# A change to a kernel

A Trainium2 kernel in raw Bass. Each change is traced through the code before it is run; then its result is given, and at the end why.

## The inputs

From the reference program:

~~~python
D_MODEL = 1024
BATCH = 1
SEQ = 512
DEPTH = 1
N_MEM = 256
A_HEADS = 8
HEAD_DIM = 64
A_WIDTH = A_HEADS * HEAD_DIM
IDX_HEADS = 4
IDX_DIM = 64
TOPK_MAX = 256
Q_BLOCK = 128
B_GROUPS = 8
B_WIDTH = D_MODEL - A_WIDTH
CONV_B_WIDTH = 31
MIX_WIDTH = A_WIDTH + B_WIDTH
ROPE_THETA = 500000.0
ROT_DIM = HEAD_DIM // 4
CROSS_HEADS = 4
CROSS_HEAD_DIM = D_MODEL // CROSS_HEADS
D_FF = 2816
FFN_CONV_WIDTH = 3
EPS = 1e-6
IN_SPLITS = (A_WIDTH, HEAD_DIM, HEAD_DIM, IDX_HEADS * IDX_DIM, IDX_DIM, IDX_HEADS, 2 * B_WIDTH)
IN_COLS = sum(IN_SPLITS)
CHUNK = 64
MIX_WIDTH_2 = D_MODEL
LRU_WIDTH = MIX_WIDTH_2 // 2
ATT_WIDTH = MIX_WIDTH_2 - LRU_WIDTH
LRU_BLOCKS = 8
LRU_BLOCK_W = LRU_WIDTH // LRU_BLOCKS
CONV_W = 4
LRU_C = 8.0
ATT_HEADS = 8
ATT_HEAD_DIM = ATT_WIDTH // ATT_HEADS
D_FF_2 = -(-8 * D_MODEL // (3 * 256)) * 256
IN_COLS_2 = 2 * LRU_WIDTH + 3 * ATT_WIDTH
_drawn_inputs = setup_inputs
def setup_inputs(seed=0):
    out = dict(first_inputs(seed))
    for name, value in second_inputs(seed + 1).items():
        if name != "x":
            out[name + "_2"] = value
    return out
def setup_inputs(seed=0):
    import zlib
    import numpy as np
    out = dict(_drawn_inputs(seed))
    spreads = {}
    factors = {'norm_mix_g': 2.844,
     'ln_b_g': 3.506,
     'ln_b_b': 3.075,
     'norm_cross_g': 8.0,
     'norm_mem_g': 8.0,
     'norm_ffn_g': 3.397,
     'ffn_conv_b': 4.715,
     'b_rg_2': 50.956,
     'b_ig_2': 27.656}
    for name, (base, spread) in spreads.items():
        noise = np.random.default_rng([zlib.crc32(name.encode()), seed]).standard_normal(out[name].shape)
        drawn = base * np.exp(spread * noise) if base else spread * noise
        out[name] = __import__('jax').numpy.asarray(drawn.astype(out[name].dtype))
    for name, factor in factors.items():
        out[name] = (out[name] * factor).astype(out[name].dtype)
    return out
~~~

## The kernel

This version passes the check below. Parts that the changes do not touch are left out, as marked.

~~~python
import numpy as np
import concourse.bass as bass
from concourse import mybir
from contextlib import ExitStack
F32 = mybir.dt.float32
F32R = mybir.dt.float32r
I32 = mybir.dt.int32
ALU = mybir.AluOpType
ACT = mybir.ActivationFunctionType
P = 128
T = 512
QB = T // P
D = 1024
KB = D // P
F = 2816
FB = F // P
FH = FB // 2
HALF = 64
A_HEADS = 8
IDX_HEADS = 4
TOPK = 128
MB = 256 // P
X_HEADS = 4
X_KB = 256 // P
TAPS = 31
TAPS_FFN = 3
TAPS_LRU = 4
EPS = 1e-6
NEG = -1e30
CHOSEN = -3e38
ROUND = 1.5 * 2.0 ** 23
TWO_PI = (6.28125, 0.0019350051879882812, 3.0199159819567e-07)
GEMMS = (("in", 16), ("kc", 8), ("vc", 8), ("out", 8), ("qc", 8), ("oc", 8), ("ffn", 2 * FB),
         ("down", 16), ("in2", 20), ("out2", 8), ("ffn2", 2 * FB), ("down2", 16))
CHUNK, TILE = {}, {}
_c = _t = 0
for _name, _n in GEMMS:
    CHUNK[_name], TILE[_name] = _c, _t
    _c += _n
    _t += _n // 2 if _name.startswith("down") or _name == "vc" else _n
CHUNKS, TILES = _c, _t
PARAMS = (("g_mix", KB), ("g_cross", KB), ("g_mem", KB), ("g_ffn", KB), ("g_final", KB),
          ("g_mix2", KB), ("g_ffn2", KB), ("g_final2", KB), ("ln_g", 4), ("ln_b", 4),
          ("g_lru", 4), ("g_att", 4), ("conv_w", 4 * TAPS), ("conv_b", 4), ("fconv_w", FB * TAPS_FFN),
          ("fconv_b", FB), ("lconv_w", 4 * TAPS_LRU), ("lconv_b", 4), ("b_rg", 4), ("b_ig", 4),
          ("lam", 4), ("freq", 1))
PCOL = {}
# ... lines 48 to 51 left out
PCOLS = _p
class Steps:
    def __init__(self, eng, sem):
        self.eng, self.sem, self.at = eng, sem, 0
    def step(self, ins):
        ins.then_inc(self.sem, 1)
        self.at = self.at + 1
    def settle(self, lag=0):
        self.eng.wait_ge(self.sem, self.at - lag)
    def then(self, ins):
        self.step(ins)
        self.settle()
    def run(self, first, end, each, body):
        start = self.at
        with self.eng.Fori(first, end) as i:
            self.at = start + (i - first) * each
            body(i)
        self.at = start + (end - first) * each
def build(nc, w8, w11, x, mem, positions, params, blockdiag, out):
    ctx = ExitStack()
    with ctx:
        def sb(name, shape, dt=F32, where=ctx):
            return where.enter_context(nc.sbuf_tensor(name, shape, dt))
        def sem(name):
            return ctx.enter_context(nc.semaphore(name))
# ... lines 77 to 90 left out
        before = sb("before", [P, P])
# ... lines 92 to 95 left out
        def col(name, n=0, width=1):
            c = PCOL[name]
            return par[:, c + n:c + n + width]
        def dcol(name, n):
            return par[:, bass.ds(PCOL[name] + n, 1)]
# ... lines 101 to 138 left out
        s1b = ExitStack()
        glu = sb("glu", [P, 4, TAPS + 1 + T], where=s1b)
        gate = sb("gate", [P, 4, T], where=s1b)
        conv = sb("conv", [P, 4, T], where=s1b)
# ... lines 143 to 190 left out
        acc = ctx.enter_context(nc.psum_tensor("acc", [P, 2, T], F32))
        aux = [ctx.enter_context(nc.psum_tensor(f"aux{i}", [P, T], F32)) for i in range(6)]
# ... lines 193 to 277 left out
        v2_out = sem("v2_out")
        v2_clear = sem("v2_clear")
        sticks = sem("sticks")
        breaks = sem("breaks")
        taken = sem("taken")
        takenT = sem("takenT")
        takenT_ready = sem("takenT_ready")
        stick_heads = sem("stick_heads")
        att_out = sem("att_out")
        out_scaled = sem("out_scaled")
        outT_done = sem("outT_done")
        outT_out = sem("outT_out")
        out_sums = sem("out_sums")
        out_ready = sem("out_ready")
        stored = sem("stored")
        OP = {"x": 0, "mem": 8, "a": 16, "out": 20, "oc": 28, "wo": 36, "h": 44,
              "down": 66, "ylru": 74, "yatt": 78, "out2": 82, "h2": 90}
        SQ = {"out": 0, "wo": 8, "down": 16, "ylru": 32, "yatt": 36, "out2": 40, "down2": 48}
        RT = {"out": 0, "wo": 1, "down": 2, "ylru": 4, "yatt": 5, "out2": 6, "down2": 7}
        DSA = [(qb, h) for qb in range(QB) for h in range(A_HEADS)]
        CROSS = [(h, qb) for h in range(X_HEADS) for qb in range(QB)]
        STICK = [(p, qb, sub) for p in range(4) for qb in range(QB) for sub in range(2)]
        CONV = [(n, k) for n in range(3) for k in range(TAPS)]
        CONV_STEPS = 24
        LN_MEAN, LN_VAR, LN_OUT, LN_LOW = 26, 28, 30, 31
        OUT_FIRST = 32
        DSA_STEPS = len(DSA) + 5
        def taps_before(step):
            return min(4 * min(step, CONV_STEPS) if step < CONV_STEPS else len(CONV), len(CONV))
        def turn_step(qb):
            return min(A_HEADS * qb + 11, DSA_STEPS - 2)
        def turns_before(j):
            return sum(turn_step(qb) < j + 2 for qb in range(QB))
        def prob_bank(j):
            return aux[2 + (j + turns_before(j)) % 2]
        def turn_bank(qb):
            return aux[2 + (min(turn_step(qb) - 1, len(DSA)) + qb) % 2]
        PROBT_USES = sorted([(j + 2, 0, j) for j in range(len(DSA))]
                            + [(turn_step(qb), 1, qb) for qb in range(QB)])
        def products_before(step):
            return min(step + 1 if step <= 2 * KB else
                       2 * KB + 1 + (step - 2 * KB) * (TAPS - 2 * KB - 1) // (CONV_STEPS - 2 * KB), TAPS)
        CROSS_PLAN = [("query", 0, 0, 8), ("query", 1, 0, 4), ("factor", 0), ("query", 1, 4, 8)]
        for n in range(2, KB):
            for half in range(2):
                step = 2 * (n - 2) + half
                CROSS_PLAN += [("query", n, 4 * half, 4 * half + 3), ("step", step),
                               ("query", n, 4 * half + 3, 4 * half + 4)]
        CROSS_PLAN.append(CROSS_PLAN.pop(-2))
        for step, piece in enumerate(((0, 0, 2), (0, 2, 4), (1, 0, 2), (1, 2, 4), (0, 4, 5), (0, 5, 6),
                                      (1, 4, 5), (1, 5, 6), ()), 12):
            if step < 20:
                CROSS_PLAN += [("step", step)]
            if piece:
                CROSS_PLAN += [("first", *piece)]
        CROSS_PLAN += [("first", 0, 6, 8), ("first", 1, 6, 8)]
        REC_PLAN = []
        def piece(n, k):
            return [("tile", n, 2 * k, 2 * k + 2)]
        for j in range(4):
            steps = [[("step", 8 * (j - 1) + i)] if j else [] for i in range(8)]
            V, Q, K = ([piece(6 + 3 * j + i, k) for k in range(4)] for i in range(3))
# ... lines 340 to 351 left out
        G, H = ([piece(n, k) for k in range(4)] for n in (18, 19))
# ... lines 353 to 363 left out
        SQUARES = [item for item in REC_PLAN if item[0] in ("square", "att_square")]
        def squares_before(*item):
            return SQ["ylru"] + SQUARES.index(item)
        SPREAD = 4
        INDEX = [(qb, h) for qb in range(1, QB) for h in range(IDX_HEADS)]
        def w8_chunk(c):
            return w8[bass.ds(c, 1)].rearrange("a p n -> (a p) n")
        def w_of(step):
            return (DSA[step][0] + 1) * P
# ... lines 373 to 375 left out
            def load(m, s, src, cols):
                sp.wait_ge(weight_low, 2 * m + s - 1)
                sp.dma_start(weights_raw[:, s, 0:cols], src).then_inc(chunk_landed[s], 16)
# ... lines 379 to 403 left out
        def _(pool):
            made = [0]
            def then(ins):
                made[0] += 1
                ins.then_inc(consts_ready, 1)
                pool.wait_ge(consts_ready, made[0])
# ... lines 410 to 431 left out
            then(g.affine_select(out=notbefore[:], in_=notbefore[:], compare_op=ALU.is_gt, fill=1.0,
                                 base=0, pattern=[[-1, P]], channel_multiplier=1))
            def low(m, s, cols):
                pool.wait_ge(weight_high, 2 * m + s + 1)
                g.tensor_tensor(weights_low[:, s, 0:cols], weights_raw[:, s, 0:cols],
                                weights_high[:, s, 0:cols].bitcast(F32), ALU.subtract
                                ).then_inc(weight_low, 1)
            def lows(first, end, cols):
                with pool.Fori(first // 2, end // 2) as m:
                    for s in range(2):
                        low(m, s, cols)
            def conv_tap(k):
                pool.wait_ge(products, k + 1)
                if k > 1:
                    pool.wait_ge(last_conv_steps, k - 1)
                g.tensor_tensor(conv[:, 3], conv[:, 3], product[:, k % 2], ALU.add
                                ).then_inc(last_conv_steps, 1)
            def scale_glu(i):
                n, s = i // 2, i % 2
                pool.wait_ge(tile_out[s], TILE["in"] // 2 + 4 + n + 1)
                t = gate[:, n] if s else glu[:, n, TAPS - 1:TAPS - 1 + T]
                g.tensor_tensor(t, t, row_factor[:], ALU.mult).then_inc(glu_scaled, 1)
            glu_tile = CHUNK["in"] + 8
            lows(0, glu_tile + 2, KB * P)
            for i in range(8):
                low((glu_tile + 2 + i) // 2, i % 2, KB * P)
                scale_glu(i)
            for c in range(CHUNK["kc"] + 2, CHUNK["out"] + 2):
                low(c // 2, c % 2, KB * P)
                conv_tap(c - CHUNK["kc"] - 1)
            for k in range(CHUNK["out"] - CHUNK["kc"] + 1, TAPS):
                conv_tap(k)
            for first, end, cols in ((CHUNK["out"] + 2, CHUNK["down"], KB * P),
                                     (CHUNK["down"], CHUNK["in2"], FH * P),
                                     (CHUNK["in2"], CHUNK["down2"], KB * P),
                                     (CHUNK["down2"], CHUNKS, FH * P)):
                lows(first, end, cols)
        NCONST = 16
        @block.scalar
        def _(act):
            a = nc.scalar
            own = Steps(act, act_steps)
            act.dma_start(par[:, 0:PCOLS], params).then_inc(params_in, 16)
            act.dma_start(sine[:].bitcast(I32), positions.partition_broadcast(P)).then_inc(positions_in, 16)
            def high(m, s, cols=KB * P):
                act.wait_ge(chunk_landed[s], 16 * (m + 1))
                act.wait_ge(chunk_done, 2 * m + s - 1)
                a.copy(weights_high[:, s, 0:cols], weights_raw[:, s, 0:cols]).then_inc(weight_high, 1)
            def high_next(m, s, cols=KB * P):
                high(m + 1, s, cols)
            def tile_done(m, s):
                act.wait_ge(chunk_done, 2 * m + s + 1)
            def first_high(s):
                act.wait_ge(chunk_landed[s], 16)
                a.copy(weights_high[:, s, 0:KB * P], weights_raw[:, s, 0:KB * P]).then_inc(weight_high, 1)
            first_high(0)
            act.wait_ge(params_in, 16)
            for k in range(KB):
                act.wait_ge(xT_done, k + 1)
# ... lines 491 to 495 left out
            def row_roots(first, end):
                for tt in range(first, end):
                    act.wait_ge(x_in[tt], 16)
                    own.step(a.activation(xn_tok[:, tt], x_tok[:, tt], ACT.Square,
                                          accum_out=tok_sum[:, tt:tt + 1]))
                own.settle()
                a.activation(tok_root[:, first:end], tok_sum[:, first:end], ACT.Sqrt, scale=1.0 / D,
                             bias=eps).then_inc(token_root, 1)
            def first_out(n, dst):
                high_next(n // 2, n % 2)
                tile_done(n // 2, n % 2)
                a.copy(dst, acc[:, n % 2]).then_inc(tile_out[n % 2], 1)
# ... lines 508 to 526 left out
            a.mul(wi[:], aux[5][:].rearrange("p (b f) -> p b f", f=P)[:, :, HALF:HALF + IDX_HEADS],
                  IDX_HEADS ** -0.5).then_inc(v_out, 1)
            for n, (qb, h) in enumerate(INDEX):
                act.wait_ge(index_logits, n + 1)
                if n >= 2:
# ... lines 532 to 542 left out
            def glu_sigmoid(n):
                act.wait_ge(glu_scaled, 2 * n + 2)
                a.activation(gate[:, n], gate[:, n], ACT.Sigmoid).then_inc(glu_gate, 1)
            for n in range(4):
                m = 4 + n
                high_next(m, 0)
                tile_done(m, 0)
                a.copy(glu[:, n, TAPS - 1:TAPS - 1 + T], acc[:, 0]).then_inc(tile_out[0], 1)
                high_next(m, 1)
                tile_done(m, 1)
# ... lines 553 to 555 left out
            glu_sigmoid(3)
            def kc_tile(n):
                m, s = CHUNK["kc"] // 2 + n // 2, n % 2
                high_next(m, s)
                a.copy(kcT[:, n], acc[:, s, 0:MB * P]).then_inc(tile_out[s], 1)
            def vc_tile(n):
                m, s = CHUNK["vc"] // 2 + n // 2, n % 2
                high_next(m, s)
                if n % 4 == 3:
                    for b in range(MB):
                        act.wait_ge(chunk_done, CHUNK["vc"] + n + 1)
                        a.copy(vc[:, b, n // 4 * T:(n // 4 + 1) * T], acc[:, b]).then_inc(tile_out[b], 1)
            def conv_product(k):
                src, weight = glu[:, 3, k:k + T], col("conv_w", 3 * TAPS + k)
                if k == 0:
                    act.wait_ge(glu_ready, 1)
                    ins = a.activation(conv[:, 3], src, ACT.Identity, scale=weight, bias=col("conv_b", 3))
                else:
                    if k >= 3:
                        act.wait_ge(last_conv_steps, k - 2)
                    ins = a.activation(product[:, k % 2], src, ACT.Copy, scale=weight)
                ins.then_inc(products, 1)
            conv_product(0)
            for step in range(DSA_STEPS):
                if step < len(DSA):
                    w = w_of(step)
                    act.wait_ge(logits_masked, step + 1)
                    qb, h = DSA[step]
                    if step >= 3:
                        act.wait_ge(probT_done, step - 2)
                    if h == 0 and qb >= 2:
                        act.wait_ge(att_scaled, qb - 1)
                    a.activation(prob[:, step % 3, 0:w], masked[:, step % 2, 0:w], ACT.Exp, scale=-1.0,
                                 bias=least[:, step % 2:step % 2 + 1],
                                 accum_out=head_total[qb % 2][:, h:h + 1]).then_inc(prob_raw, 1)
                j = step - 2
                if 0 <= j < len(DSA):
                    w = w_of(j)
                    act.wait_ge(probT_done, j + 1)
                    if j >= 2:
                        act.wait_ge(heads_done, j - 1)
                    a.copy(probT[:, j % 2, 0:w], prob_bank(j)[:, 0:w]).then_inc(probT_ready, 1)
                if step < KB:
                    kc_tile(step)
                elif step < 2 * KB:
                    vc_tile(step - KB)
                for qb in range(QB):
                    if step == turn_step(qb) + 1:
                        act.wait_ge(att_turned, qb + 1)
                        a.copy(a_high[:, 0:4, qb * P:(qb + 1) * P],
                               turn_bank(qb)[:].rearrange("p (b f) -> p b f", f=P)).then_inc(operand_high, 1)
                for k in range(products_before(step), products_before(step + 1)):
                    conv_product(k)
                if step == LN_MEAN:
                    for n in range(4):
                        act.wait_ge(centred, n + 1)
                        a.activation(gate[:, n], conv[:, n], ACT.Square).then_inc(centred_squared, 1)
                if step == LN_VAR:
                    act.wait_ge(variance_ready, 1)
                    a.activation(tok_root[:, 0:QB], acc[:, 1, 0:QB], ACT.Sqrt, scale=1.0 / (4 * P), bias=eps
                                 ).then_inc(ln_root, 1)
                if step in (LN_OUT, LN_OUT + 1):
                    for n in (0, 1) if step == LN_OUT else (2, 3):
                        act.wait_ge(ln_scaled, n + 1)
                        own.then(a.activation(conv[:, n], conv[:, n], ACT.Silu, scale=col("ln_g", n),
                                              bias=col("ln_b", n)))
                        a.copy(a_high[:, 4 + n], conv[:, n]).then_inc(b_high_ready, 1)
            def take_root(rt, bank, width):
                act.wait_ge(sums_ready, rt + 1)
                a.activation(tok_root[:, 0:QB], bank[:, 0:QB], ACT.Sqrt, scale=1.0 / width, bias=eps
                             ).then_inc(root_ready, 1)
            def residual_tile(m, s, n, sq, op, gain, dst):
                act.wait_ge(tile_out[s], m + 1)
                if sq is not None:
                    act.wait_ge(summed, sq + n)
                    a.activation(square[:], residual[:, bass.ds(n, 1)], ACT.Square
                                 ).then_inc(squared, 1)
                a.activation(dst[:, bass.ds(n, 1)], residual[:, bass.ds(n, 1)], ACT.Copy,
                             scale=dcol(gain, n)).then_inc(operand_high, 1)
            def residual_gemm(name, sq, op, gain, dst):
                first = CHUNK[name] // 2
                tile = TILE[name] // 2
                with act.Fori(0, KB // 2) as i:
                    for s in range(2):
                        high_next(first + i, s)
                        residual_tile(tile + i, s, 2 * i + s, sq, op, gain, dst)
# ... lines 642 to 673 left out
            def ffn(name, dst, last_cols, rt, base_):
                def pair(m, n, first=False, cols=KB * P):
                    high_next(m, 0, cols)
                    if first:
                        take_root(rt, aux[0], D)
                    if name == "ffn":
                        act.wait_ge(gate_ready, n + 1)
                    else:
                        act.wait_ge(tile_out[0], TILE[name] // 2 + n + 1)
                    a.activation(work[:, 0], work[:, 0], ACT.Silu).then_inc(silu_ready, 1)
                    high_next(m, 1, cols)
                    act.wait_ge(hidden_ready, base_ + n + 1)
                    a.copy(dst[:, bass.ds(n, 1)], work[:, bass.ds(1, 1)]).then_inc(operand_high, 1)
# ... lines 687 to 692 left out
            def down_tile(m, t, s, n, next_cols):
                high(m + 1, 0, next_cols)
                high(m + 1, 1, next_cols)
                act.wait_ge(tile_out[s], t + 1)
                act.wait_ge(summed, SQ["down"] + 2 * n)
                a.activation(square[:], residual[:, bass.ds(n, 1)], ACT.Square).then_inc(squared, 1)
                a.activation(work[:, bass.ds(0, 1)], residual[:, bass.ds(n, 1)], ACT.Square,
                             scale=dcol("g_final", n)).then_inc(squared, 1)
                a.activation(a_high[:, bass.ds(n, 1)], residual[:, bass.ds(n, 1)], ACT.Copy,
                             scale=both_gains[:, bass.ds(n, 1)]).then_inc(operand_high, 1)
            with act.Fori(0, 3) as i:
                for s in range(2):
                    down_tile(CHUNK["down"] // 2 + 2 * i + s, TILE["down"] // 2 + i, s, 2 * i + s, FH * P)
            for s in range(2):
                down_tile(CHUNK["down"] // 2 + 6 + s, TILE["down"] // 2 + 3, s, 6 + s,
                          FH * P if s == 0 else KB * P)
            c0, t0 = CHUNK["in2"] // 2, TILE["in2"] // 2
            act.dma_start(lru_weights[:], blockdiag).then_inc(blockdiag_in, 16)
            high_next(c0, 0)
# ... lines 712 to 719 left out
            def gelu(n):
                act.wait_ge(tile_out[n % 2], t0 + (2 if n < 2 else 9) + 1)
                a.activation(lru_gate[:, n], lru_gate[:, n], ACT.Gelu_apprx_tanh).then_inc(gelu_ready, 1)
            gelu(0)
            gelu(1)
            def squares(src, n, before_, count, sem_):
                act.wait_ge(sem_, count)
                act.wait_ge(summed, before_)
                a.activation(square[:], src[:, n], ACT.Square).then_inc(squared, 1)
            def high_parts(src, block0):
                for n in range(4):
                    act.wait_ge(y_scaled, block0 + n + 1)
                    a.copy(y_high[:, block0 + n], src[:, n]).then_inc(operand_high, 1)
# ... lines 733 to 802 left out
            def back(n):
                act.wait_ge(outT_done, n + 1)
                a.copy(y_tok[:, :, n * P:(n + 1) * P],
                       aux[2 + n % 2][:].rearrange("p (b f) -> p b f", f=P)).then_inc(outT_out, 1)
# ... lines 807 to 821 left out
            for n in range(KB):
                last_tile(CHUNK["down2"] // 2 + n, TILE["down2"] // 2 + n // 2, n % 2, n, n < KB - 1)
            back(KB - 1)
            act.wait_ge(out_sums, 1)
# ... lines 826 to 828 left out
        def _(dve):
            v = nc.vector
            own = Steps(dve, dve_steps)
            def scale_rows(tt):
                dve.wait_ge(token_root, 1)
                own.then(v.reciprocal(tok_factor[:, tt:tt + 1], tok_root[:, tt:tt + 1]))
                v.tensor_scalar(xn_tok[:, tt], x_tok[:, tt], tok_factor[:, tt:tt + 1], None, ALU.mult
                                ).then_inc(token_scaled, 1)
# ... lines 837 to 848 left out
            for piece in TWO_PI:
                own.then(v.scalar_tensor_tensor(sine[:], cosine[:], -piece, sine[:], ALU.mult, ALU.add))
            v.tensor_scalar(sine[:], sine[:], 3.1415925, -3.1415925, ALU.min, ALU.max
                            ).then_inc(angle_ready, 1)
            dve.wait_ge(angle_ready, 1)
            v.scalar_tensor_tensor(cosine[:], sine[:], -1.0, sine[:], ALU.mult, ALU.max
                                   ).then_inc(angle_ready, 1)
            v.scalar_tensor_tensor(sp[:, 0:4], col("lam", 0, 4), -1.0, col("lam", 0, 4), ALU.mult, ALU.max
                                   ).then_inc(angle_ready, 1)
            own.step(v.tensor_tensor(both_gains, col("g_final", 0, KB), col("g_mix2", 0, KB), ALU.mult))
# ... lines 859 to 865 left out
            def rope(n, t, rows, bank):
                dve.wait_ge(rotated, n + 1)
                own.step(v.tensor_tensor(t, t, cosine[0:rows], ALU.mult))
                own.then(v.tensor_tensor(turned[0:rows], bank[0:rows], sine[0:rows], ALU.mult))
                v.tensor_tensor(t, t, turned[0:rows], ALU.add).then_inc(roped, 1)
                dve.wait_ge(roped, n + 1)
# ... lines 872 to 884 left out
            dve.wait_ge(v_out, 2)
            for n, (qb, h) in enumerate(INDEX):
                dve.wait_ge(rel_ready, n + 1)
                w = (qb + 1) * P
# ... lines 889 to 899 left out
            for _ in range(TOPK // 8):
                for n, row in enumerate(rows):
                    own.settle(lag=2)
                    own.step(v.max(best[n], row))
                for n, row in enumerate(rows):
                    own.settle(lag=2)
                    own.step(v.match_replace(out=row, in_to_replace=best[n], in_values=row,
# ... lines 907 to 911 left out
            for n in range(4):
                rope(4 + n, qT[:, n], P, aux[n])
            def conv_tap(i):
                n, k = CONV[i]
                src, weight = glu[:, n, k:k + T], col("conv_w", n * TAPS + k)
                if k == 0:
                    ins = v.tensor_scalar(aux[5][:], src, weight, col("conv_b", n), ALU.mult, ALU.add)
                else:
                    dve.wait_ge(conv_steps, i)
                    dst = conv[:, n] if k == TAPS - 1 else aux[5][:]
                    ins = v.scalar_tensor_tensor(dst, src, weight, aux[5][:], ALU.mult, ALU.add)
                ins.then_inc(conv_steps, 1)
            def glu_product(n):
                dve.wait_ge(glu_gate, n + 1)
                body = glu[:, n, TAPS - 1:TAPS - 1 + T]
                own.then(v.tensor_tensor(body, body, gate[:, n], ALU.mult))
# ... lines 928 to 984 left out
            def token_factor(rt):
                dve.wait_ge(root_ready, rt + 1)
                v.reciprocal(tok_factor[:, 0:QB], tok_root[:, 0:QB]).then_inc(factor_ready, 1)
            def new_factor(rt):
                token_factor(rt)
                dve.wait_ge(factor_spread, rt + 1)
                own.then(v.tensor_copy(row_factor[:], aux[0][:]))
            def residual_tile(c, t, s, n):
                dve.wait_ge(chunk_done, c)
                v.tensor_tensor(residual[:, bass.ds(n, 1)].rearrange("p a n -> p (a n)"), acc[:, s],
                                residual[:, bass.ds(n, 1)].rearrange("p a n -> p (a n)"), ALU.add
                                ).then_inc(tile_out[s], 1)
                dve.wait_ge(tile_out[s], t + 1)
            def at(x, n):
                return x[:, bass.ds(n, 1)].rearrange("p a n -> p (a n)")
            def add_squares(count, total_, squares):
                dve.wait_ge(squared, count)
                v.tensor_tensor(total_, total_, squares, ALU.add).then_inc(summed, 1)
            def low_part(dst, src_high, n, gain, count):
                dve.wait_ge(operand_high, count)
                v.scalar_tensor_tensor(at(dst, n), at(residual, n), gain, at(src_high, n).bitcast(F32),
                                       ALU.mult, ALU.subtract).then_inc(operand_low, 1)
            def residual_gemm(name, sq, op, gain, dst_high, dst_low):
                own.then(v.memset(square_sum[:], 0.0))
                def body(i):
                    for s in range(2):
                        n = 2 * i + s
                        residual_tile(CHUNK[name] + n + 1, TILE[name] // 2 + i, s, n)
                        add_squares(sq + n + 1, square_sum[:], square[:])
                        low_part(dst_low, dst_high, n, dcol(gain, n), op + n + 1)
                        dve.wait_ge(summed, sq + n + 1)
                own.run(0, KB // 2, 0, body)
# ... lines 1017 to 1094 left out
            def down(i):
                for s in range(2):
                    n = 2 * i + s
                    residual_tile(CHUNK["down"] + 2 * n + 2, TILE["down"] // 2 + i, s, n)
                    add_squares(SQ["down"] + 2 * n + 1, square_sum[:], square[:])
                    add_squares(SQ["down"] + 2 * n + 2, work[:, 1], work[:, 0])
                    low_part(a_low, a_high, n, both_gains[:, bass.ds(n, 1)], OP["down"] + n + 1)
                    dve.wait_ge(summed, SQ["down"] + 2 * n + 2)
# ... lines 1103 to 1117 left out
            def out_of(n, dst):
                dve.wait_ge(chunk_done, CHUNK["in2"] + n + 1)
                v.tensor_tensor(dst, acc[:, n % 2], row_factor[:], ALU.mult).then_inc(tile_out[n % 2], 1)
                dve.wait_ge(tile_out[n % 2], TILE["in2"] // 2 + n // 2 + 1)
            for n in range(6):
                out_of(n, lru_in[:, n, TAPS_LRU - 1:TAPS_LRU - 1 + T] if n < 4 else lru_gate[:, n - 4])
# ... lines 1124 to 1131 left out
            def scale_parts(rt, src, gain):
                dve.wait_ge(factor_spread, rt + 1)
                for n in range(4):
                    v.scalar_tensor_tensor(src[:, n], src[:, n], col(gain, n), aux[5][:], ALU.mult, ALU.mult
                                           ).then_inc(y_scaled, 1)
            def low_parts(src, op, block0):
                for n in range(4):
                    dve.wait_ge(operand_high, op + n + 1)
                    v.tensor_tensor(y_low[:, block0 + n], src[:, n], y_high[:, block0 + n].bitcast(F32),
                                    ALU.subtract).then_inc(operand_low, 1)
            def stick_step(step):
# ... lines 1143 to 1147 left out
                dve.wait_ge(breaks, 2 * step + 2)
                own.step(v.tensor_tensor(stay[:, i, w - P:w], stay[:, i, w - P:w], notbefore[:], ALU.max))
                own.then(v.tensor_tensor(take[:, to, w - P:w], take[:, to, w - P:w], before[:], ALU.mult))
                back = stay[:, i, 0:w][:, ::-1]
# ... lines 1152 to 1225 left out
            for n in range(KB):
                residual_tile(CHUNK["down2"] + 2 * n + 2, TILE["down2"] // 2 + n // 2, n % 2, n)
                add_squares(SQ["down2"] + n + 1, square_sum[:], square[:])
                dve.wait_ge(summed, SQ["down2"] + n + 1)
# ... lines 1230 to 1236 left out
        def _(pe):
            t_ = nc.tensor
            A = (a_high, a_low)
            B = (b_high, b_low)
            M = (m_high, m_low)
            O = (o_high, o_low)
            Y = (y_high, y_low)
            H = (h_high, h_low)
            def chunk(m, s, blocks, bank, operand, k0=0, start=True, stop=True, ready=None, cols=T,
                      before_block=None, first=0, opens=0, closes=None):
                pe.wait_ge(weight_low, 2 * m + s + 1)
                high, low = operand
                closes = (FH if blocks == FH else KB) - 1 if closes is None else closes
                for k in range(first, blocks):
                    if before_block:
                        before_block(k)
                    if ready is not None:
                        pe.wait_ge(operand_low, ready + k + 1)
                    wide = slice(k * P, (k + 1) * P)
                    passes = ((weights_high, high), (weights_high, low), (weights_low, high))
                    for n, (w, x_) in enumerate(passes):
                        last = t_.matmul(acc[:, bank, 0:cols], w[:, s, wide], x_[:, k0 + k, 0:cols],
                                         start=start and k == opens and n == 0,
                                         stop=stop and k == closes and n == 2)
                if blocks == closes + 1:
                    last.then_inc(chunk_done, 1)
            def free(bank, t):
                pe.wait_ge(tile_out[bank], t)
            def gemm_pair(name, i, operand, cols=T):
                m, t = CHUNK[name] // 2 + i, TILE[name] // 2 + i
                for s in range(2):
                    free(s, t)
                    chunk(m, s, KB, s, operand, cols=cols)
            def gemm(name, pairs, operand, ready=None, sums=None, spreads=None, cols=T):
                m, t = CHUNK[name] // 2, TILE[name] // 2
                free(0, t)
                chunk(m, 0, KB, 0, operand, ready=ready, cols=cols)
                if sums:
                    sums()
                free(1, t)
                chunk(m, 1, SPREAD, 1, operand, cols=cols)
                if spreads:
# ... lines 1279 to 1282 left out
            def gemm_rest(name, pairs, operand):
                with pe.Fori(1, pairs) as i:
                    gemm_pair(name, i, operand)
            def first_tile(name, n, operand, ready, k, end):
                if k == 0:
                    free(n, TILE[name] // 2)
                chunk(CHUNK[name] // 2, n, end, n, operand, ready=ready, first=k)
            def sum_features(count, src, bank):
                pe.wait_ge(summed, count)
                for tt in range(QB):
                    last = t_.matmul(bank[:, tt:tt + 1], src[:, tt * P:(tt + 1) * P],
                                     ones[:, 0:1], start=True, stop=True)
                last.then_inc(sums_ready, 1)
            def spread(factor, bank):
                for tt in range(QB):
                    last = t_.matmul(bank[:, tt * P:(tt + 1) * P],
                                     factor[:, tt:tt + 1].broadcast_to([P, P]), ident[:],
                                     start=True, stop=True)
                return last
            def spread_factor(rt, bank):
                pe.wait_ge(factor_ready, rt + 1)
                spread(tok_factor, bank).then_inc(factor_spread, 1)
            pe.wait_ge(consts_ready, NCONST)
            def turn_x(k):
                if k >= 6:
                    pe.wait_ge(operand_low, k - 5)
                    pe.wait_ge(residual_in, k - 5)
                for tt in range(QB):
                    if k == 0:
                        pe.wait_ge(x_in[tt], 16)
                    last = t_.transpose(aux[k % 6][:, tt * P:(tt + 1) * P],
                                        x_tok[:, tt, k * P:(k + 1) * P], ident[:])
                last.then_inc(xT_done, 1)
            for k in range(3):
                turn_x(k)
            def in_tile(n):
                m, s = n // 2, n % 2
                if m:
                    free(s, m)
                chunk(m, s, KB, s, A, ready=0 if n == 0 else None,
                      before_block=(lambda k: turn_x(k + 3) if k + 3 < KB else None) if n == 0 else None)
            def rotation(src, rows, bank):
                t_.matmul(bank[0:rows], rotate[0:rows, 0:rows], src, start=True, stop=True
                          ).then_inc(rotated, 1)
# ... lines 1327 to 1347 left out
            for k in range(KB):
# ... lines 1349 to 1353 left out
                last.then_inc(mT_done, 1)
            for n, src in enumerate((kv, kiwi)):
                pe.wait_ge(doubled_out, n + 1)
                pe.wait_ge(kv_scaled, n + 1)
# ... lines 1358 to 1362 left out
            pe.wait_ge(v_out, 2)
            for n, (qb, h) in enumerate(INDEX):
                if n >= 4:
                    pe.wait_ge(rel_ready, n - 3)
# ... lines 1367 to 1379 left out
            for n in range(9, 16):
                in_tile(n)
            def values_chunk(n):
                m, s, part = CHUNK["vc"] // 2 + n // 2, n % 2, n % 4
                if part == 0:
                    for b in range(MB):
                        free(b, TILE["vc"] // 2 + n // 4)
                pe.wait_ge(weight_low, 2 * m + s + 1)
                for k in range(2):
                    for b in range(MB):
                        rows, wide = slice(b * P, (b + 1) * P), slice(k * T, (k + 1) * T)
                        for p_, (w, x_) in enumerate(((weights_high, m_high), (weights_high, m_low),
                                                      (weights_low, m_high))):
                            last = t_.matmul(acc[:, b], x_[:, 2 * part + k, rows], w[:, s, wide],
                                             start=part == 0 and k == 0 and p_ == 0,
                                             stop=part == 3 and k == 1 and p_ == 2)
                last.then_inc(chunk_done, 1)
            def bank_free(j, is_turn):
                at = PROBT_USES.index((turn_step(j), 1, j) if is_turn else (j + 2, 0, j))
                if at >= 2:
                    _, turned_, before_ = PROBT_USES[at - 2]
                    if turned_:
                        pe.wait_ge(operand_low, OP["a"] + before_ + 1)
                    else:
                        pe.wait_ge(probT_ready, before_ + 1)
            pe.wait_ge(roped, 8)
            for step in range(DSA_STEPS):
                if step < len(DSA):
                    qb, h = DSA[step]
                    if step >= 2:
                        pe.wait_ge(logits_masked, step - 1)
                    w, rows = (qb + 1) * P, slice(h % 2 * HALF, h % 2 * HALF + HALF)
                    t_.matmul(aux[h % 2][:, 0:w], qT[rows, h // 2, qb * P:(qb + 1) * P], kT[rows, 0:w],
                              start=True, stop=True).then_inc(logits, 1)
                j = step - 2
                if 0 <= j < len(DSA):
                    pe.wait_ge(prob_raw, j + 1)
                    bank_free(j, False)
                    for b in range(DSA[j][0] + 1):
                        last = t_.transpose(prob_bank(j)[:, b * P:(b + 1) * P],
                                            prob[:, j % 3, b * P:(b + 1) * P], ident[:])
                    last.then_inc(probT_done, 1)
                if step < KB:
                    m, s = CHUNK["kc"] // 2 + step // 2, step % 2
                    free(s, TILE["kc"] // 2 + step // 2)
                    chunk(m, s, KB, s, M, cols=MB * P)
                elif step < 2 * KB:
                    values_chunk(step - KB)
                j = step - 3
                if 0 <= j < len(DSA):
                    qb, h = DSA[j]
                    pe.wait_ge(probT_ready, j + 1)
                    if qb and h == 0:
                        pe.wait_ge(att_scaled, qb)
                    for b in range(qb + 1):
                        last = t_.matmul(aux[4][:, h * HALF:(h + 1) * HALF], probT[:, j % 2, b * P:(b + 1) * P],
                                         v_tok[:, b], start=b == 0, stop=b == qb)
                    last.then_inc(heads_done, 1)
                for qb in range(QB):
                    if step == turn_step(qb):
                        pe.wait_ge(att_scaled, qb + 1)
                        bank_free(qb, True)
                        for b in range(4):
                            last = t_.transpose(turn_bank(qb)[:, b * P:(b + 1) * P],
                                                att_tok[:, b * P:(b + 1) * P], ident[:])
                        last.then_inc(att_turned, 1)
                if step == LN_MEAN:
                    pe.wait_ge(tile_out[0], TILE["out"] // 2)
                    pe.wait_ge(conv_steps, len(CONV))
                    pe.wait_ge(last_conv_steps, TAPS - 1)
                    for n in range(4):
                        last = t_.matmul(acc[:, 0], ones[:], conv[:, n], start=n == 0, stop=n == 3)
                    last.then_inc(mean_ready, 1)
                if step == LN_VAR:
                    pe.wait_ge(tile_out[1], TILE["out"] // 2)
                    pe.wait_ge(centred_squared, 4)
                    for tt in range(QB):
# ... lines 1457 to 1473 left out
            def cross_step(step):
                if step < len(CROSS):
                    h, qb = CROSS[step]
                    if qb == 0:
                        for s in range(2):
                            pe.wait_ge(tile_out[s], TILE["qc"] // 2 + h + 1)
                    if step >= 2:
                        pe.wait_ge(x_masked, step - 1)
# ... lines 1482 to 1507 left out
            for what, n, *span in CROSS_PLAN:
                if what == "query":
                    if span[0] == 0:
                        free(n % 2, TILE["qc"] // 2 + n // 2)
                    chunk(CHUNK["qc"] // 2 + n // 2, n % 2, span[1], n % 2, B,
                          ready=OP["out"] if n == 0 else None, first=span[0])
# ... lines 1514 to 1525 left out
            def down(name, n, t, s, ready=None, between=None):
                m = CHUNK[name] // 2 + n
                free(s, t)
                for half in range(2):
                    chunk(m, half, FH, s, H, k0=half * FH, start=half == 0, stop=half == 1,
                          ready=None if ready is None else ready + half * FH)
                    if between and half == 0:
                        between()
            def down_gemm(name, ready, after=None):
                for s in range(2):
                    down(name, s, TILE[name] // 2, s, ready=ready if s == 0 else None)
                with pe.Fori(1, KB // 2) as i:
                    for s in range(2):
                        down(name, 2 * i + s, TILE[name] // 2 + i, s)
            down_gemm("down", OP["h"])
            def two_sums():
                sum_features(SQ["down"] + 2 * KB, square_sum[:], aux[0])
                sum_features(SQ["down"] + 2 * KB, work[:, 1], aux[1])
            def two_factors():
                pe.wait_ge(factor_ready, RT["down"] + 2)
                spread(first_factor, aux[1]).then_inc(factor_spread, 1)
                spread(tok_factor, aux[0]).then_inc(factor_spread, 1)
            gemm("in2", 3, A, OP["down"], sums=two_sums, spreads=two_factors)
            def in2_tile(n, k, end):
                m, s = CHUNK["in2"] // 2 + n // 2, n % 2
                if k == 0:
                    free(s, TILE["in2"] // 2 + n // 2)
                chunk(m, s, end, s, A, first=k)
            pe.wait_ge(blockdiag_in, 16)
            def stick_step(step):
                if step < len(STICK):
                    p, qb, sub = STICK[step]
                    if step % 8 == 0:
                        pe.wait_ge(v2_out, 2 * (p + 1))
                        for n in (7 + 3 * p, 8 + 3 * p):
                            pe.wait_ge(tile_out[n % 2], TILE["in2"] // 2 + n // 2 + 1)
                    if step >= 2:
                        pe.wait_ge(breaks, 2 * (step - 1))
# ... lines 1564 to 1586 left out
            for what, *n in REC_PLAN:
# ... lines 1588 to 1599 left out
                elif what == "turn":
                    pe.wait_ge(tile_out[j % 2], TILE["in2"] // 2 + (6 + 3 * j) // 2 + 1)
                    pe.wait_ge(lgates_ready, 2 * j + 2)
                    for b in range(QB):
# ... lines 1604 to 1624 left out
            def turn_out(n):
                pe.wait_ge(out_scaled, n + 1)
                if n >= 2:
                    pe.wait_ge(outT_out, n - 1)
                for b in range(QB):
                    last = t_.transpose(aux[2 + n % 2][:, b * P:(b + 1) * P],
                                        work[:, n % 2, b * P:(b + 1) * P], ident[:])
                last.then_inc(outT_done, 1)
            for n in range(KB):
                down("down2", n, TILE["down2"] // 2 + n // 2, n % 2, ready=OP["h2"] if n == 0 else None,
                     between=(lambda: turn_out(n - 1)) if n else None)
            turn_out(KB - 1)
# ... lines 1637 to 1641 left out
def _column_blocks(w, starts, width=P):
    rows = w.shape[0] // P
    cut = np.stack([w[:, s:s + width] for s in starts])
    return cut.reshape(len(starts), rows, P, width).transpose(0, 2, 1, 3).reshape(len(starts), P, -1)
def _row_pairs(w):
    cut = w.reshape(4, 2, P, 2, T)
    return cut.transpose(3, 0, 2, 1, 4).reshape(8, P, -1)
def _columns(v):
    v = v.reshape(-1, v.shape[-1] // P, P)
    return v.transpose(2, 1, 0).reshape(P, -1)
def kernel(**a):
# ... lines 1653 to 1691 left out
    blockdiag = np.zeros((P, 2, 4, P), np.float32)
    for r, name in enumerate(("w_rg_2", "w_ig_2")):
        for n in range(8):
            at = slice(n % 2 * HALF, n % 2 * HALF + HALF)
# ... lines 1696 to 1702 left out
    aps = [nc.dram_tensor(k, v.shape, mybir.dt.from_np(v.dtype), kind="ExternalInput").ap()
           for k, v in arrays.items()]
    out = nc.dram_tensor("out", (T, D), F32, kind="ExternalOutput").ap()
# ... lines 1706 to 1709 left out
~~~

## The check

Each version is built for the chip and then run in the instruction-level simulator with its race detector on. The run must end, and the outputs must be finite and agree with the reference within bounds. A version can fail by a data race, a semaphore race, a deadlock, NaN or inf, wrong values, a read of memory that it has not written, or a refusal by the build. The simulator fills memory that was never written with NaN and refuses most reads of bytes that still belong to an earlier tile.

## Change 1, to the kernel above

~~~diff
--- before.py
+++ after.py
@@ -302,6 +302,8 @@
         LN_MEAN, LN_VAR, LN_OUT, LN_LOW = 26, 28, 30, 31
         OUT_FIRST = 32
         DSA_STEPS = len(DSA) + 5
+        MEMORY_AT = (0, 1, 3, 4, 6, 7, 9, 10, 12, 13, 15, 17, 19, 21, 23, 25)
+        MEMORY = {step: n for n, step in enumerate(MEMORY_AT)}
         def taps_before(step):
             return min(4 * min(step, CONV_STEPS) if step < CONV_STEPS else len(CONV), len(CONV))
         def turn_step(qb):
@@ -595,10 +597,12 @@
                     if j >= 2:
                         act.wait_ge(heads_done, j - 1)
                     a.copy(probT[:, j % 2, 0:w], prob_bank(j)[:, 0:w]).then_inc(probT_ready, 1)
-                if step < KB:
-                    kc_tile(step)
-                elif step < 2 * KB:
-                    vc_tile(step - KB)
+                if step in MEMORY:
+                    n = MEMORY[step]
+                    if n < KB:
+                        kc_tile(n)
+                    else:
+                        vc_tile(n - KB)
                 for qb in range(QB):
                     if step == turn_step(qb) + 1:
                         act.wait_ge(att_turned, qb + 1)
@@ -1419,12 +1423,13 @@
                         last = t_.transpose(prob_bank(j)[:, b * P:(b + 1) * P],
                                             prob[:, j % 3, b * P:(b + 1) * P], ident[:])
                     last.then_inc(probT_done, 1)
-                if step < KB:
-                    m, s = CHUNK["kc"] // 2 + step // 2, step % 2
-                    free(s, TILE["kc"] // 2 + step // 2)
+                n = MEMORY.get(step, 2 * KB)
+                if n < KB:
+                    m, s = CHUNK["kc"] // 2 + n // 2, n % 2
+                    free(s, TILE["kc"] // 2 + n // 2)
                     chunk(m, s, KB, s, M, cols=MB * P)
-                elif step < 2 * KB:
-                    values_chunk(step - KB)
+                elif n < 2 * KB:
+                    values_chunk(n - KB)
                 j = step - 3
                 if 0 <= j < len(DSA):
                     qb, h = DSA[j]
~~~

### Trace

1. The diff, hunk by hunk.
 - Hunk 1 adds `MEMORY_AT`, 16 step numbers from 0 to 25, and its inverse `MEMORY`. Both are Python constants.
 - Hunk 2 (ScalarE) calls `kc_tile(n)` or `vc_tile(n - KB)` only at steps in `MEMORY`, formerly at steps 0 to 15. It touches `weights_raw`, `weights_high`, `kcT`, `vc`, `acc`, `chunk_landed`, `chunk_done`, `weight_high` and `tile_out`.
 - Hunk 3 (TensorE) moves the `kc` matmuls and `values_chunk` to the same steps. It touches `acc` banks 0 and 1, `m_high`, `m_low`, `weights_high`, `weights_low`, `weight_low`, `tile_out` and `chunk_done`.

2. The constants. `MEMORY_AT` has 16 entries, so n runs from 0 to 15: 8 `kc` tiles at steps 0, 1, 3, 4, 6, 7, 9, 10 and 8 `vc` chunks at steps 12, 13, 15, 17, 19, 21, 23, 25. `DSA_STEPS` is 32 + 5 = 37, so every entry is reached. In TensorE, `MEMORY.get(step, 2 * KB)` gives 16 at other steps, and neither branch is taken. All 16 chunks are still issued once, in the same order. No new operand, shape or buffer appears.

3. Does the local `n` disturb anything? In the ScalarE loop it is reassigned before each use (`for n in range(4)` at `LN_MEAN`, for example). In TensorE the `LN_MEAN` loop rebinds it too, and the next trip starts with `MEMORY.get`. This closes.

4. Semaphore counts of the weight stream. `CHUNK["kc"]` is 16, after the 16 chunks of "in". `high(m, s)` copies chunk 2m+s and raises `weight_high`; Pool's `low` waits `weight_high, 2 * m + s + 1`, so chunk c needs count c+1. The last "in" tiles call `high_next(7, 0)` and `high_next(7, 1)`, which are chunks 16 and 17, leaving `weight_high` at 18.
 - `kc_tile(n)` calls `high_next(8 + n // 2, n % 2)`, which copies chunk 18 + n and brings `weight_high` to 19 + n.
 - Its own wait is `chunk_done, 2 * m + s - 1`, for chunk 18 + n the value 17 + n, which is the completion of chunk 16 + n. TensorE issues that chunk at the same step number. Tiles 0 and 1 stay at steps 0 and 1, so these pairs agree.

5. TensorE and ScalarE against each other. At step 3 TensorE runs tile 2 with `free(0, TILE["kc"] // 2 + 1)`, met by ScalarE's `a.copy(kcT[:, n], ...)` of tile 0 at step 0. Its `weight_low` wait for chunk 18 needs ScalarE's tile 0 and Pool's `low(9, 0)`. Both come earlier. The accumulator reuse stays guarded by the same `tile_out` and `chunk_done` waits, moved with the calls.

6. What else on ScalarE or Pool depends on where these tiles stand? ScalarE's loop also runs `for k in range(products_before(step), products_before(step + 1)): conv_product(k)`, whose schedule is not altered. For step up to 16, `products_before(step)` is step + 1, so step s issues product s + 1, after the memory tile of that step.
 - `conv_product(k)` for k of 3 or more waits `last_conv_steps, k - 2`.
 - Pool raises `last_conv_steps` once in each `conv_tap(k)`, starting at k = 1, so value v means that tap v is done.
 - Pool interleaves these: `for c in range(CHUNK["kc"] + 2, CHUNK["out"] + 2): low(c // 2, c % 2, KB * P); conv_tap(c - CHUNK["kc"] - 1)`. Thus tap k follows `low` of chunk 17 + k, which needs `weight_high` at 18 + k, given by memory tile k - 1.
 - Put together: product k needs tap k - 2, which needs memory tile k - 3. At step s this is tile s - 2. Formerly tile s - 2 ran at step s - 2, two steps ahead.

7. Is tile s - 2 still issued by step s on ScalarE? By hand:
 - step 2: product 3 needs tap 1 and tile 0, at step 0. Met.
 - step 3: product 4 needs tile 1, at step 1. Met.
 - step 4: product 5 needs tile 2, at step 3. Met.
 - step 5: product 6 needs tile 3, at step 4. Met.
 - step 6: product 7 needs tile 4, at step 6, issued before the product in that step. Met.
 - step 7: product 8 needs tile 5, at step 7, likewise. Met.
 - step 8: product 9 needs tap 7 and tile 6. `MEMORY_AT[6]` is 9. Not met.

8. The state at step 8 in numbers. ScalarE has run tiles 0 to 5, so `weight_high` is 24. Pool has done `low` of chunks 18 to 23 and taps 1 to 6, the last when product 6 was there, so `last_conv_steps` is 6. Pool then stands at `low(12, 0)` for chunk 24, in `pool.wait_ge(weight_high, 25)`. ScalarE stands in `act.wait_ge(last_conv_steps, 7)` before product 9. Value 25 comes only from `kc_tile(6)`, at ScalarE's step 9, behind the standing wait. Value 7 comes only from `conv_tap(7)`, behind Pool's standing wait. The Trainium skill's architecture page says that each engine has its own instruction stream and that engines synchronize only through semaphores; nothing lets either stream pass its wait.

9. Could another increment free it? `last_conv_steps` is raised only in `conv_tap` on Pool among the printed lines, and its `k - 1` self-wait confirms value k per tap k. `weight_high` is raised only by `high` and `first_high` on ScalarE, which is itself stopped. The count is one per chunk, and an extra increment in the left-out lines would break the `2 * m + s + 1` waits of the passing code. Step 8 lies before any other consumer could alter this. The cycle holds on every schedule, whatever the DMA or matmul timing.

10. Remaining places. The last `vc` chunk is at step 25 and its copies of `acc` precede `LN_MEAN` at 26, where TensorE waits `tile_out[0], TILE["out"] // 2`; `LN_VAR` waits on `tile_out[1]` likewise. No conflict appears there, though it is not reached. Before step 8, the changed calls keep all waits on `acc` and the weight slots, so no race is met first.

11. Forecast. The one fault found is a closed cycle: ScalarE at product 9 waits for Pool's tap 7, and Pool waits before it for the high part of chunk 24, which ScalarE makes only at step 9. It is certain, and it comes before any output. The run should stop without ending.

Verdict before the run: it deadlocks (chance of passing: 3 in 100).

### Result

The version deadlocked.

~~~text
DeadlockException: Deadlock detected!
simulate(): machine quiescent with 17 timeline(s) still parked — deadlock:
  Core 0: ACT waits for PL, PL waits for ACT.
  The program has branches, so an instruction said to be still to come may never run.
  Core 0: ACT is stuck at I-747 (Activation, kernel.py:578): last_conv_steps (Sem152) is 6 and must be >= 7. PL I-309 (TensorTensor, kernel.py:449) would add 1, but comes 2 instructions after I-306, where PL is stuck; 23 more instructions would add to it.
  Core 0: PL is stuck at I-306 (TensorTensor, kernel.py:438): weight_high (Sem102) is 24 and must be >= 25. ACT I-756 (TensorCopy, kernel.py:481) would add 1, but comes 6 instructions after I-747, where ACT is stuck; 75 more instructions would add to it.
  Core 0: PE is stuck at I-4808 (Matmult, kernel.py:1440): probT_ready (Sem167) is 7 and must be >= 8. ACT I-753 (
~~~

## Trying a fix

Step 8 of the trace found this: ACT stuck at `last_conv_steps` 6 of 7, PL at `weight_high` 24 of 25. The PE line is cut after its wait for `probT_ready` 8. Pool's `low` and `conv_tap` calls must follow ScalarE's new order, which keeps `MEMORY_AT`.

~~~diff
--- before.py
+++ after.py
@@ -459,9 +459,10 @@
                 low((glu_tile + 2 + i) // 2, i % 2, KB * P)
                 scale_glu(i)
-            for c in range(CHUNK["kc"] + 2, CHUNK["out"] + 2):
-                low(c // 2, c % 2, KB * P)
-                conv_tap(c - CHUNK["kc"] - 1)
-            for k in range(CHUNK["out"] - CHUNK["kc"] + 1, TAPS):
-                conv_tap(k)
+            for step in range(DSA_STEPS):
+                if step in MEMORY:
+                    c = CHUNK["kc"] + 2 + MEMORY[step]
+                    low(c // 2, c % 2, KB * P)
+                for k in range(products_before(step), products_before(step + 1)):
+                    conv_tap(k)
             for first, end, cols in ((CHUNK["out"] + 2, CHUNK["down"], KB * P),
                                      (CHUNK["down"], CHUNK["in2"], FH * P),
~~~

Pool now takes chunks 18 to 33 and taps 1 to 30 once each, in ScalarE's order. Tap 7 belongs to step 6, before `low` of chunk 24 at step 9, so product 9 can run. Every Pool wait names work that ScalarE issues earlier. The remaining risk is a left-out line that relies on the memory tiles ending by step 15, such as a buffer shared with `m_high`; the printed waits show none. Chance of passing: 88 in 100.

The patched version passed the check.

The passing run confirms the forecast: the cycle is gone, and no second fault showed. The patched version was not run on a chip. The patch cures the fault and keeps `MEMORY_AT`; in exchange, `low` of chunk 33 now stands behind tap 30. "Every Pool wait names work that ScalarE issues earlier" is too wide: `conv_tap` also waits `last_conv_steps, k - 1`, which Pool raises itself.

## Why change 1 failed

The rule comes from the code's waits: an increment cannot free a wait that stands before it in its own stream, nor a wait on another engine, when its own stream must first pass a wait that only that engine's later work can meet. Before the change tile n ran at step n, so tile 6 came two steps before product 9. The architecture page has engines run their own streams, synchronized only by semaphores, so a chip would hang too (not run).

The trace in hindsight. The forecast was right, by the real cause. Step 7 decided it, finding tile 6 missing at product 9, and step 8 gave the values that the message prints. Step 9 rested in part on left-out lines; the message settles that doubt, since it places the next increments of both semaphores behind the stuck instructions. Step 9's claim that the `k - 1` self-wait confirms value k is false: a wait for at least a count also passes at a higher one. Step 10's look at the later steps was not reached by the failing run; the patched version ran through them and passed.

To carry over. When work is moved to other steps, check every other engine whose in-order stream interleaves that work with another chain: for each wait, find the increment it needs and see whether the new schedule puts it behind a wait that can be met only by what the waiting engine does later.
